# A change to a kernel

A Trainium2 kernel in Tile for eight cores. Each change is traced through the code before it is run; then its result is given, and at the end why.

## The inputs

From the reference program:

~~~python
D_MODEL = 1024
BATCH = 1
SEQ = 1024
DEPTH = 2
N_A_LAYERS = DEPTH // 2
N_B_LAYERS = DEPTH - N_A_LAYERS
M_EXPAND = 2
M_D_INNER = M_EXPAND * D_MODEL
M_HEADDIM = 64
M_HEADS = M_D_INNER // M_HEADDIM
M_GROUPS = 4
M_D_STATE = 128
M_D_CONV = 4
M_CHUNK = 128
M_CONV_DIM = M_D_INNER + 2 * M_GROUPS * M_D_STATE
M_IN_DIM = 2 * M_D_INNER + 2 * M_GROUPS * M_D_STATE + M_HEADS
SB_HEAD_DIM = 64
SB_HEADS = D_MODEL // SB_HEAD_DIM
SB_WIDTH = SB_HEADS * SB_HEAD_DIM
SB_BLOCK = 128
EPS = 1e-6
kernel_name = 'yoco_mamba2_stickbreaking_adaln'
_drawn_inputs = setup_float32
def setup_float32(seed: int = 0) -> dict:
    key = jax.random.key(0)
    ks = jax.random.split(key, 24)
    f32 = jnp.float32
    def nrm(k, shape, fan_in, mult=1.0):
        return jax.random.normal(k, shape, f32) * (mult * fan_in ** -0.5)
    def gain(k, shape):
        return 1.0 + 0.05 * jax.random.normal(k, shape, f32)
    def small(k, shape):
        return 0.01 * jax.random.normal(k, shape, f32)
    x = jax.random.normal(ks[0], (BATCH, SEQ, D_MODEL), f32)
    c = jax.random.normal(ks[1], (BATCH, D_MODEL), f32)
    ada_w = nrm(ks[2], (DEPTH, D_MODEL, 3 * D_MODEL), D_MODEL, 0.5)
    ada_b = small(ks[3], (DEPTH, 3 * D_MODEL))
    norm_g = gain(ks[4], (DEPTH, D_MODEL))
    m_in_w = nrm(ks[5], (N_A_LAYERS, D_MODEL, M_IN_DIM), D_MODEL)
    m_conv_w = nrm(ks[6], (N_A_LAYERS, M_D_CONV, M_CONV_DIM), M_D_CONV)
    m_conv_b = small(ks[7], (N_A_LAYERS, M_CONV_DIM))
    dt0 = jnp.exp(jax.random.uniform(ks[8], (N_A_LAYERS, M_HEADS), f32,
                                     np.log(1e-3).astype(np.float32), np.log(1e-1).astype(np.float32)))
    m_dt_bias = dt0 + jnp.log(-jnp.expm1(-dt0))
    m_a_log = jnp.log(jax.random.uniform(ks[9], (N_A_LAYERS, M_HEADS), f32, 1.0, 16.0))
    m_d = 1.0 + 0.1 * jax.random.normal(ks[10], (N_A_LAYERS, M_HEADS), f32)
    m_norm_g = gain(ks[11], (N_A_LAYERS, M_D_INNER))
    m_out_w = nrm(ks[12], (N_A_LAYERS, M_D_INNER, D_MODEL), M_D_INNER)
    kv_ada_w = nrm(ks[13], (D_MODEL, 2 * D_MODEL), D_MODEL, 0.5)
    kv_ada_b = small(ks[14], (2 * D_MODEL,))
    kv_norm_g = gain(ks[15], (D_MODEL,))
    kv_w = nrm(ks[16], (D_MODEL, 2 * SB_WIDTH), D_MODEL)
    sb_in_w = nrm(ks[17], (N_B_LAYERS, D_MODEL, 2 * SB_WIDTH), D_MODEL)
    sb_out_w = nrm(ks[18], (N_B_LAYERS, SB_WIDTH, D_MODEL), SB_WIDTH)
    final_g = gain(ks[19], (D_MODEL,))
    return {'x': x, 'c': c, 'ada_w': ada_w, 'ada_b': ada_b, 'norm_g': norm_g,
            'm_in_w': m_in_w, 'm_conv_w': m_conv_w, 'm_conv_b': m_conv_b,
            'm_dt_bias': m_dt_bias, 'm_a_log': m_a_log, 'm_d': m_d,
            'm_norm_g': m_norm_g, 'm_out_w': m_out_w,
            'kv_ada_w': kv_ada_w, 'kv_ada_b': kv_ada_b, 'kv_norm_g': kv_norm_g, 'kv_w': kv_w,
            'sb_in_w': sb_in_w, 'sb_out_w': sb_out_w, 'final_g': final_g}
def setup_float32(seed=0):
    import zlib
    import numpy as np
    out = dict(_drawn_inputs(seed))
    spreads = {}
    factors = {'ada_b': 4.536,
     'm_conv_b': 8.0,
     'm_d': 2.99,
     'm_norm_g': 3.998,
     'kv_ada_b': 8.0,
     'kv_norm_g': 7.829}
    for name, (base, spread) in spreads.items():
        noise = np.random.default_rng([zlib.crc32(name.encode()), seed]).standard_normal(out[name].shape)
        drawn = base * np.exp(spread * noise) if base else spread * noise
        out[name] = __import__('jax').numpy.asarray(drawn.astype(out[name].dtype))
    for name, factor in factors.items():
        out[name] = (out[name] * factor).astype(out[name].dtype)
    return out
def setup_inputs():
    return {k: jnp.asarray(v).astype(jnp.bfloat16) for k, v in setup_float32(0).items()}
~~~

## The kernel

This version passes the check below. Parts that the changes do not touch are left out, as marked.

~~~python
import itertools
from contextlib import ExitStack
import concourse.bass as bass
from concourse import mybir
from concourse.libnrt import PhysicalAddress
from concourse.replica_groups import get_dma_mask_from_physical, logical_to_physical_core_id
BF = mybir.dt.bfloat16
F32 = mybir.dt.float32
F16 = mybir.dt.float16
ACT = mybir.ActivationFunctionType
ALU = mybir.AluOpType
GROUPS = [list(range(8))]
EPS = 1e-6
NLE = "natural_log_exp_and_others"
SILU = "silu_and_others"
SPLUS = "softplus"
def input_shard_spec():
    eight = ("core_a", "core_b", "hbm")
    return {
        "c": (None, eight),
        "ada_w": (None, eight, None),
        "kv_ada_w": (eight, None),
    }
def kernel(tc, ins, outs):
    with tc.manual_schedule(engines={mybir.EngineType.Activation}):
        body(tc, ins, outs)
def interleave(*gens):
    live = [[g, n] for g, n in gens]
    while live:
        for item in list(live):
            for _ in range(item[1]):
                try:
                    next(item[0])
                except StopIteration:
                    live.remove(item)
                    break
def run(g):
    for _ in g:
        pass
def body(tc, ins, outs):
    nc = tc.nc
    out = outs[0]
    pid = nc.partition_id()
    grp = pid // 2
    V, S, P, T = nc.vector, nc.scalar, nc.gpsimd, nc.tensor
    es = ExitStack()
    with es:
        cst = es.enter_context(tc.sbuf_pool(name="cst", bufs=1))
        ps = es.enter_context(tc.psum_pool(name="ps", bufs=1))
        esa = ExitStack()
        pa = esa.enter_context(tc.sbuf_pool(name="pa", bufs=1))
        def psum(shape, dt=F32, tag="mm"):
            return ps.tile(shape, dt, tag=tag, bufs={"mm": 3, "pac": 2, "aux": 1, "tr": 2}[tag], name=tag)
        def sb(shape, dt=BF, name=None, pool=None):
            return (pool or cst).tile(shape, dt, name=name)
        def tt(o, a, b, op, eng=None):
            return (eng or V).tensor_tensor(out=o, in0=a, in1=b, op=op)
        def act(o, i, f, **kw):
            return S.activation(out=o, in_=i, func=f, **kw)
        def mm(o, l, r, st, sp, **kw):
            return T.matmul(o, l, r, start=st, stop=sp, **kw)
        def exchange(dst, src, nm, repeat=None, rearrange=None):
            with tc.collective(replica_groups=GROUPS, shared_outs=[dst], sems=1, stream=nm) as cc:
                (s,) = cc.sems
                inc = cc.remote_dma_broadcast_einops(dst, src, remote_sem=s, repeat=repeat, rearrange=rearrange)
                cc.wait_inc(s, inc, acquire=[dst])
        def gather_on_rank0(dst, src, nm):
            with tc.collective(replica_groups=GROUPS, shared_outs=[dst], sems=1, stream=nm) as cc:
                (sem,) = cc.sems
                for arm in tc.SwitchCoreId([mybir.EngineType.Pool]):
                    rank = arm.logical % 8
                    phys = [logical_to_physical_core_id(arm.logical - rank + r, arm.node_id_4) for r in range(8)]
                    to = PhysicalAddress.from_phys(phys[0], node_id=arm.node_id_4)
                    masks = [get_dma_mask_from_physical(p, phys[0]) for p in phys]
                    cc.remote_dma(dst[:, rank, :], src, remote_sem=sem, pid=to.pnc, routing_id=to.rid, dma_engine_mask=masks[rank])
                    if rank == 0:
                        cc.wait_inc(sem, sum(bin(m).count("1") for m in masks), acquire=[dst])
        def pair_share(dst, src, nm):
            with tc.collective(replica_groups=GROUPS, shared_outs=[dst], sems=1, stream=nm) as cc:
                (sem,) = cc.sems
                for arm in tc.SwitchCoreId([mybir.EngineType.Pool]):
# ... lines 82 to 84 left out
                    for r in (rank, rank ^ 1):
# ... lines 86 to 88 left out
                        inc += bin(get_dma_mask_from_physical(phys[r], phys[rank])).count("1")
                    cc.wait_inc(sem, inc, acquire=[dst])
        pe = esa.enter_context(tc.sbuf_pool(name="pe", bufs=1))
        ccol = sb([128, 1], BF, "ccol")
        xnat = sb([128, 1024], BF, "xnat", pe)
        adaA = sb([128, 2048], BF, "adaA", pe)
        adaB = sb([128, 6144], BF, "adaB", pa)
        prm = [sb([64, 128], BF, f"prm{i}", pe) for i in range(2)]
        S.dma_start(out=ccol[:], in_=ins["c"].rearrange("a p -> p a"))
        nc.sync.dma_start(out=adaA[:], in_=ins["ada_w"][0, :, 0:2048])
        for q in range(2):
            nc.sync.dma_start(out=xnat[64 * q:64 * q + 64, :], in_=ins["x"][0][bass.ds(pid * 64 + 512 * q, 64), :])
        nc.sync.dma_start(out=prm[0][0:48, :], in_=ins["ada_b"].rearrange("l (a p) -> (l a) p", p=128))
        nc.sync.dma_start(out=prm[0][48:64, :], in_=ins["norm_g"].rearrange("l (a p) -> (l a) p", p=128))
        cwr = ins["m_conv_w"][0]
        bc0 = grp * 128 + (pid % 2) * 512
        conv_cols = [pid * 256, pid * 256 + 128, bc0 + 2048]
        rows = [
            (0, ins["kv_ada_b"].rearrange("(a p) -> a p", p=128), 16),
            (16, ins["kv_norm_g"].rearrange("(a p) -> a p", p=128), 8),
            (24, ins["m_norm_g"].rearrange("l (a p) -> (l a) p", p=128), 16),
            (40, ins["final_g"].rearrange("(a p) -> a p", p=128), 8),
        ] + [(48 + 4 * i, cwr[:, bass.ds(c0, 128)], 4) for i, c0 in enumerate(conv_cols)]
        mw = ins["m_in_w"][0].rearrange("(k p) n -> p k n", p=128)
        wBCD = pa.tile([128, 8, 132], BF, name="wBCD")
        wX = pa.tile([128, 8, 256], BF, name="wX")
        wZ = pa.tile([128, 8, 256], BF, name="wZ")
        nc.sync.dma_start(out=wBCD[:, :, 0:128], in_=mw[:, :, bass.ds(bc0 + 4096, 128)])
        for r0, src, n in rows:
# ... lines 118 to 129 left out
        ident = sb([128, 128], BF, "ident")
        ones = sb([128, 128], BF, "ones")
        nones = sb([128, 128], F16, "nones")
        smask = sb([128, 128], BF, "smask")
        o1024 = sb([128, 128], BF, "o1024")
        o512 = sb([128, 128], BF, "o512")
        triU = sb([128, 128], BF, "triU")
        ntriI = sb([128, 128], F16, "ntriI")
        epsc = sb([128, 1], F32, "epsc")
# ... lines 139 to 143 left out
        P.affine_select(out=ident[:], in_=ones[:], pattern=[[1, 128]], compare_op=ALU.is_equal, fill=0.0, base=0, channel_multiplier=-1)
        P.affine_select(out=triU[:], in_=ones[:], pattern=[[1, 128]], compare_op=ALU.is_ge, fill=0.0, base=0, channel_multiplier=-1)
        ntriU = sb([128, 128], BF, "ntriU")
        P.affine_select(out=ntriU[:], in_=nones[:], pattern=[[1, 128]], compare_op=ALU.is_ge, fill=0.0, base=0, channel_multiplier=-1)
        P.affine_select(out=ntriI[:], in_=nones[:], pattern=[[-1, 128]], compare_op=ALU.is_ge, fill=0.0, base=0, channel_multiplier=1)
        P.memset(smask[:], 0.0)
        P.affine_select(out=smask[:], in_=smask[:], pattern=[[1, 128]], compare_op=ALU.is_gt, fill=-1e30, base=0, channel_multiplier=-1)
        nmask = sb([128, 4, 128], BF, "nmask")
        P.memset(nmask[:], 0.0)
        P.affine_select(out=nmask[:], in_=nmask[:], pattern=[[0, 4], [1, 128]], compare_op=ALU.is_ge, fill=-1e30, base=0, channel_multiplier=-1)
        S.preload_act_table_set(SILU)
        cact = sb([128, 1], BF, "cact")
        act(cact[:], ccol[:], ACT.Silu)
        S.preload_act_table_set(NLE)
        vec = sb([128, 64], F32, "vec")
        pcol = sb([128, 128], F32, "pcol")
        recs = {}
        def ada_part(src, lo, n, nm):
            pt = psum([128, n], F32, "pac")
            for i in range(n):
                mm(pt[:, i:i + 1], src[:, i * 128:(i + 1) * 128], cact[:], True, True)
            part = sb([128, n], F32, "part" + nm)
            V.tensor_copy(out=part[:], in_=pt[:])
            rec = recs[nm] = sb([128, 8, n], F32, "rec" + nm)
            exchange(rec[:], part[:], "ada" + nm, repeat="R p f -> S p R f")
            if nm == "a":
                V.tensor_copy(out=wX[0:1, 0, 0:1], in_=part[0:1, 0:1])
                load_late()
            with tc.high_priority():
                V.tensor_reduce(out=vec[:, lo:lo + n], in_=rec[:].rearrange("p r f -> p f r"), axis=mybir.AxisListType.X, op=ALU.add)
                tt(vec[:, lo:lo + n], vec[:, lo:lo + n], pcol[:, lo:lo + n], ALU.add)
        def warm(n, src):
            pw = psum([128, 512], tag="pac")
            for _ in range(n):
                mm(pw[:], ident[:], src, True, True)
        def mk_gs(scale_lo, g_lo, nm):
            t = sb([128, 8], F32, "gs" + nm)
            V.scalar_tensor_tensor(out=t[:], in0=vec[:, scale_lo:scale_lo + 8], scalar=1.0, in1=pcol[:, g_lo:g_lo + 8], op0=ALU.add, op1=ALU.mult)
            return t
        xT = sb([128, 2, 8, 64], BF, "xT")
        px = psum([128, 8, 128], BF, "aux")
        for j in range(8):
            T.transpose(px[:, j, :], xnat[:, j * 128:(j + 1) * 128], ident[:])
        for q in range(2):
            V.tensor_copy(out=xT[:, q], in_=px[:, :, 64 * q:64 * q + 64])
        def norm_T(src, pool, nm):
            sq = pool.tile([128, 8, 64], BF, name="sq" + nm)
            tt(sq[:], src, src, ALU.mult)
            pm = psum([128, 64], F32, "aux")
            for j in range(8):
                mm(pm[:], o1024[:], sq[:, j, :], j == 0, j == 7)
            r = pool.tile([128, 64], F32, name="r" + nm)
            act(r[:], pm[:], ACT.Ln, bias=epsc[:])
            act(r[:], r[:], ACT.Exp, scale=-0.5)
            return r
        def bc8(r):
            return r[:].unsqueeze(1).broadcast_to([128, 8, 64])
        def gather_T(src, dst, nm):
            for j in range(0, 8, 4):
                exchange(dst[j // 4][:], src[:, j:j + 4, :], f"g{nm}{j}", repeat="R p j t -> S p j R t")
        hA = [[cst.tile([128, 4, 8, 64], BF, name=f"hA{q}{i}") for i in range(2)] for q in range(2)]
        xn = [sb([128, 8, 64], BF, f"xn{q}") for q in range(2)]
        pp = psum([128, 2, 64], BF, "tr")
        T.transpose(pp[:, 0, :], prm[0][:], ident[0:64, 0:64])
        V.tensor_copy(out=pcol[:, 0:48], in_=pp[:, 0, 0:48])
        V.tensor_copy(out=pcol[:, 64:80], in_=pp[:, 0, 48:64])
        for q in range(2):
            r = rx = norm_T(xT[:, q], cst, f"x{q}")
            tt(xn[q][:], xT[:, q], bc8(r), ALU.mult)
        wsrc = sb([128, 512], BF, "wsrc", pe)
        V.memset(wsrc[:], 0.0)
        V.tensor_copy(out=wsrc[0:1, 0:1], in_=rx[0:1, 0:1])
        with tc.high_priority():
            ada_part(adaA, 0, 16, "a")
            gsA = mk_gs(8, 64, "A")
            for q in range(2):
# ... lines 220 to 224 left out
                gather_T(xn[q], hA[q], f"x{q}")
        warm(7, wsrc[:])
        warm(4, xn[0][:].rearrange("p j t -> p (j t)"))
        V.tensor_copy(out=wZ[0:1, 0, 0:1], in_=xn[1][0:1, 7, 0:1])
        nc.sync.dma_start(out=wZ[:], in_=mw[:, :, bass.ds(pid * 256, 256)])
        pp2 = psum([128, 64], BF, "tr")
        T.transpose(pp2[:, 0:60], prm[1][0:60], ident[0:60, 0:60])
        V.tensor_copy(out=pcol[:, 48:64], in_=pp2[:, 0:16])
        V.tensor_copy(out=pcol[:, 80:124], in_=pp2[:, 16:60])
        cwf = pcol[:, 112:124].rearrange("p (i j) -> p i j", i=3)
        def cols(h, k, t0, n):
            return h[k // 4][:, k % 4, t0 // 64:(t0 + n) // 64, :].rearrange("p a t -> p (a t)")
        def gated(t, ap):
            P.tensor_copy(out=t[0:1, 0, 0:1], in_=ap)
        wO = pa.tile([128, 16, 1024], BF, name="wO")
# ... lines 240 to 242 left out
        wG = sb([128, 8, 128], BF, "wG")
        wF = sb([128, 8, 1024], BF, "wF")
        kvw = ins["kv_w"].rearrange("(k p) n -> p k n", p=128)
        sbw = ins["sb_in_w"][0].rearrange("(k p) n -> p k n", p=128)
        adaB6 = adaB[:].rearrange("p (a b) -> p a b", a=6)
        pins = {}
        def after(nm, cond=True):
            return tc.issue_after(pins[nm].ins) if cond else ExitStack()
        def mk_shift(lo, nm):
            t = sb([128, 8], BF, "sh" + nm)
            pins["sh"] = V.tensor_copy(out=t[:], in_=vec[:, lo:lo + 8])
            return t
        def col_bias(pt, w, c0, sh):
            for k in range(8):
                mm(pt, w[:, k, c0:c0 + 128], sh[:, k:k + 1], k == 0, k == 7)
        def row_bias(pt, w, c0, n, sh):
            for k in range(8):
                mm(pt, sh[:, k:k + 1].broadcast_to([128, 128]), w[:, k, c0:c0 + n], k == 0, k == 7)
        dbias = sb([128, 4], F32, "dbias")
        V.tensor_copy(out=dbias[:], in_=dtb)
        aneg = sb([128, 4], F32, "aneg")
        act(aneg[:], alog, ACT.Exp)
        V.tensor_scalar(out=aneg[:], in0=aneg[:], scalar1=-1.0, scalar2=None, op0=ALU.mult)
# ... lines 266 to 270 left out
        V.tensor_copy(out=mng[:], in_=pcol[:, 88:104])
        cbf = sb([128, 3], F32, "cbf")
        V.tensor_copy(out=cbf[:], in_=cb[:])
        tmp = esa.enter_context(tc.sbuf_pool(name="tmp", bufs=2, reuse_waits="tile"))
        dt = sb([128, 8, 4], F32, "dt")
        am = sb([128, 8, 4], BF, "am")
# ... lines 277 to 280 left out
        def dt_stage(q):
# ... lines 282 to 287 left out
            raw = tmp.tile(b, F32, name="raw")
            tt(raw[:], pdt[:], dbias[:].unsqueeze(1).broadcast_to(b), ALU.add)
            yield
            ax = tmp.tile(b, F32, name="ax")
# ... lines 292 to 306 left out
        u = [pa.tile([128, 1028], BF, name=f"u{i}") for i in range(3)]
        for i in range(3):
            V.memset(u[i][:, 0:3], 0.0)
        xbc = [pa.tile([128, 1024], BF, name=f"xbc{i}") for i in range(3)]
        bc = [pa.tile([128, 2, 512], BF, name=f"bc{q}") for q in range(2)]
        sz = pa.tile([128, 8, 256], BF, name="sz")
        wsel = {0: (wX, 0), 1: (wX, 128), 2: (wBCD, 0)}
        accs = {}
        def inproj_xbc(q, order=(2, 0, 1)):
            for i in order:
# ... lines 317 to 322 left out
                acc = tmp.tile([128, 512], F32, name=f"acc{q}{i}", bufs=1)[:]
# ... lines 324 to 329 left out
        def silu_xbc(q, tiles):
            hs = slice(512 * q, 512 * q + 512)
            for i in tiles:
                act(xbc[i][:, hs], accs[q, i], ACT.Silu)
                if i == 2:
                    pair_share(bc[q][:], xbc[i][:, hs], f"bc{q}")
        def z_stage(q):
            for c in range(4):
                pt = psum([128, 256])
                for k in range(8):
                    pins["z"] = mm(pt[:], cols(hA[q], k, c * 128, 128), wZ[:, k, :], k == 0, k == 7)
                if c == 0:
                    yield
                act(sz[:, 4 * q + c, :], pt[:], ACT.Silu)
                if c == 1:
                    yield
        b4 = [128, 4, 128]
        yT = [pa.tile([128, 8, 2, 64], BF, name=f"yT{q}") for q in range(2)]
        state = [None, None]
        sd = {}
        def ssd_a(c):
            ts = slice(c * 128, c * 128 + 128)
            BT, CT = (bc[c // 4][:, i, c % 4 * 128:c % 4 * 128 + 128] for i in range(2))
            pac2 = psum(b4, tag="pac")
            for h in range(4):
                mm(pac2[:, h, :], am[:, c, h:h + 1].broadcast_to([128, 128]), triU[:], h == 0, False, skip_group_check=True)
            mm(pac2[:], ntriU[:], am[:, c, :].unsqueeze(2).broadcast_to(b4), False, False, skip_group_check=True)
            mm(pac2[:], ident[:], nmask[:], False, True, skip_group_check=True)
            psc = psum([128, 128], F32, "aux")
            with after("z", c < 2):
                mm(psc[:], BT, CT, True, True)
            ptr = psum([128, 3, 128], BF, "tr")
            T.transpose(ptr[:, 0, :], xbc[0][:, ts], ident[:])
            T.transpose(ptr[:, 1, :], xbc[1][:, ts], ident[:])
            T.transpose(ptr[:, 2, :], BT, ident[:])
            L = tmp.tile(b4, BF, name="L", bufs=3)
            act(L[:], pac2[:], ACT.Exp)
            sc = tmp.tile([128, 128], BF, name="sc", bufs=3)
            S.copy(sc[:], psc[:])
            xdt = tmp.tile([128, 4, 64], BF, name="xdt", bufs=4)
            with after("sh", c < 2):
                tt(xdt[:], ptr[:, 0:2, :].rearrange("p a (b c) -> p (a b) c", b=2), dt[:, c, :].unsqueeze(2).broadcast_to([128, 4, 64]), ALU.mult)
            Bn = xw = None
            if c < 7:
                Bn = tmp.tile([128, 128], BF, name="Bn", bufs=3)
                S.copy(Bn[:], ptr[:, 2, :])
                xw = tmp.tile([128, 4, 64], BF, name="xw", bufs=3)
                tt(xw[:], xdt[:], wend[:, c, :].unsqueeze(2).broadcast_to([128, 4, 64]), ALU.mult, eng=P)
            sd[c] = [L, sc, xdt, Bn, xw]
        def ssd_b(c):
# ... lines 380 to 389 left out
            if c < 7:
                st2 = tmp.tile([128, 4, 64], BF, name="st", bufs=2)
                S.copy(st2[:], pso[:, 0])
                if c < 6:
                    sdc = tmp.tile([128, 4, 64], BF, name="sdc")
# ... lines 395 to 398 left out
            if c > 0:
                yo = tmp.tile([128, 4, 64], BF, name="yo")
                tt(yo[:], pso[:, 1], eac[:, c, :].unsqueeze(2).broadcast_to([128, 4, 64]), ALU.mult)
            M = tmp.tile(b4, BF, name="M")
# ... lines 403 to 405 left out
        def ssd_c(c):
# ... lines 407 to 413 left out
            for h in range(4):
                mm(py[:, h, :], M[:, h, :], xdt[:, h, :], False, h == 3, skip_group_check=True)
            yn = tmp.tile([128, 256], BF, name="yn")
            tt(yn[:], py[:].rearrange("p a b -> p (a b)"), sz[:, c, :], ALU.mult)
            sd[c] = yn
        def ssd_d(c):
            yn = sd.pop(c)
            q, cc = c // 4, c % 4
            pty = psum([128, 2, 128], BF, "tr")
            for ct in range(2):
                T.transpose(pty[:, ct, :], yn[:, ct * 128:(ct + 1) * 128], ident[:])
            S.copy(yT[q][:, 2 * cc:2 * cc + 2].rearrange("p s a t -> p a s t"), pty[:].rearrange("p a (s t) -> p a s t", s=2))
        def ssd():
            ssd_a(0)
            ssd_a(1)
            ssd_b(0)
            for c in range(8):
                if c < 7:
                    ssd_b(c + 1)
                yield
                if c < 6:
                    ssd_a(c + 2)
                yield
                ssd_c(c)
                if c > 0:
                    ssd_d(c - 1)
                yield
            ssd_d(7)
        yall = [sb([128, 8, 2, 64], BF, f"yall{q}") for q in range(2)]
        x1T = [sb([128, 8, 64], F32, f"x1T{q}") for q in range(2)]
        hB = hA
        rowx = []
        def row_stage(q):
# ... lines 447 to 449 left out
            sq = tmp.tile([128, 4, 4, 64], BF, name="ysq")
            with after("yb", q == 1):
                tt(sq[:], ya, ya, ALU.mult)
            yb = tmp.tile([128, 4, 4, 64], BF, name="yb")
# ... lines 454 to 460 left out
            r = tmp.tile([128, 4, 64], F32, name="yr")
            act(r[:], pm[:], ACT.Ln, bias=epsc[:])
            rb = tmp.tile([128, 4, 64], BF, name="yrb")
# ... lines 464 to 475 left out
            for i, po in enumerate(pos):
                n = 4
                ds = slice(n * i, n * i + n)
                t = tmp.tile([128, n, 64], F32, name="x1m")
# ... lines 480 to 483 left out
            xn = tmp.tile([128, 8, 64], BF, name="xn1")
            tt(xn[:], x1T[q][:], bc8(r), ALU.mult)
            rowx.append(xn[:].rearrange("p j t -> p (j t)"))
            gather_T(xn, hB[q], f"y{q}")
            yield
        def layer2_weights():
            gsK = mk_gs(56, 80, "K")
            shK = mk_shift(48, "K")
            gsQ = mk_gs(32, 72, "Q")
            shQ = mk_shift(24, "Q")
            pb2 = psum([128, 3], F32, "tr")
            for i, (w, sh) in enumerate([(wK, shK), (wQ, shQ), (wG, shQ)]):
                col_bias(pb2[:, i:i + 1], w, 0, sh)
            V.tensor_copy(out=kqb[:], in_=pb2[:])
            pvb = psum([128, 128], F32, "tr")
            row_bias(pvb[:], wV, 0, 128, shK)
            V.tensor_copy(out=vbias[:], in_=pvb[:])
            yield
            for k in range(8):
                for w, gs in ((wK, gsK), (wQ, gsQ)):
                    tc.keep_in_program_order(P.tensor_scalar(out=w[:, k, :], in0=w[:, k, :], scalar1=gs[:, k:k + 1], scalar2=None, op0=ALU.mult))
                yield
            for w, gs in ((wV, gsK), (wG, gsQ)):
                for k in range(8):
                    act(w[:, k, :], w[:, k, :], ACT.Copy, scale=gs[:, k:k + 1])
                yield
        L2 = {"K": wK, "Q": wQ, "V": wV, "G": wG}
        kqb = sb([128, 3], F32, "kqb")
        vbias = sb([128, 128], F32, "vbias")
        kT = sb([128, 2, 1024], BF, "kT")
        for h in range(2):
            P.memset(kT[64 - 64 * h:128 - 64 * h, h, :], 0.0)
        qT = sb([128, 1024], BF, "qT")
        sg = sb([128, 1024], BF, "sg")
        vn = sb([128, 8, 128], BF, "vn")
        def kq_stage(q):
            for nm in "KQ":
                pt = psum([128, 512], tag="pac")
                for k in range(8):
                    mm(pt[:], L2[nm][:, k, :], cols(hB[q], k, 0, 512), k == 0, k == 7)
                hs = slice(q * 512, q * 512 + 512)
                if nm == "K":
                    for h in range(2):
                        hp = slice(64 * h, 64 * h + 64)
                        V.tensor_scalar(out=kT[hp, h, hs], in0=pt[hp], scalar1=kqb[hp, 0:1], scalar2=None, op0=ALU.add)
                else:
                    V.tensor_scalar(out=qT[:, hs], in0=pt[:], scalar1=kqb[:, 1:2], scalar2=0.125, op0=ALU.add, op1=ALU.mult)
                yield
        def g_stage(q):
            pt = psum([128, 512], tag="pac")
            for k in range(8):
                mm(pt[:], L2["G"][:, k, :], cols(hB[q], k, 0, 512), k == 0, k == 7)
            V.tensor_scalar(out=graw[:, q * 512:q * 512 + 512], in0=pt[:], scalar1=kqb[:, 2:3], scalar2=None, op0=ALU.add)
        def g_silu(q):
            hs = slice(q * 512, q * 512 + 512)
            e = at.tile([128, 512], F32, name="ge", bufs=2)
            V.tensor_scalar(out=e[:], in0=graw[:, hs], scalar1=-1.0, scalar2=80.0, op0=ALU.mult, op1=ALU.min)
            act(e[:], e[:], ACT.Exp)
            act(e[:], e[:], ACT.Ln, bias=1.0)
            act(e[:], e[:], ACT.Exp, scale=-1.0)
            tt(sg[:, hs], e[:], graw[:, hs], ALU.mult)
        def v_stage(q):
            for c in range(4):
                pt = psum([128, 128], tag="tr")
                for k in range(8):
                    mm(pt[:], cols(hB[q], k, c * 128, 128), L2["V"][:, k, :], k == 0, k == 7)
                tt(vn[:, 4 * q + c, :], pt[:], vbias[:], ALU.add)
                yield
        sp, SS = {}, {}
        def rng(q, i):
            return max(0, i * 128 - 512 * q)
        def logits(q, i, st_only):
            c0 = rng(q, i)
            pts = []
            for h in range(2):
                pt = psum([128, 512], tag="mm" if st_only else next(banks))
                mm(pt[:, 0:512 - c0], kT[:, h, i * 128:i * 128 + 128], qT[:, 512 * q + c0:512 * q + 512], True, st_only, skip_group_check=True)
                pts.append(pt)
            return pts
        def sp_stage(q, at):
            for i in range(4 * q + 3, -1, -1):
                n = 512 - rng(q, i)
                for h, pt in enumerate(logits(q, i, True)):
                    key = (q, h, i)
                    sp[key] = at.tile([128, n], F16, name=f"sp{q}{h}{i}")
                    act(sp[key][:], pt[:, 0:n], ACT.Softplus)
                    if i >= 4 * q:
                        P.affine_select(out=sp[key][:, 0:128], in_=sp[key][:, 0:128], pattern=[[1, 128]], compare_op=ALU.is_gt, fill=0.0, base=0, channel_multiplier=-1)
                    if i == 4 * q + 3:
                        continue
                    up = (q, h, i + 1)
                    if i == 4 * q + 2:
                        SS[key] = sp[up]
                        continue
                    w1 = 512 - rng(q, i + 1)
                    w2 = SS[up].shape[1]
                    t = at.tile([128, w1], F16, name=f"ss{q}{h}{i}")
                    if w1 > w2:
                        V.tensor_copy(out=t[:, 0:w1 - w2], in_=sp[up][:, 0:w1 - w2])
                    tt(t[:, w1 - w2:], sp[up][:, w1 - w2:], SS[up][:], ALU.add)
                    SS[key] = t
                yield
        og = [sb([128, 8, 64], BF, f"og{q}") for q in range(2)]
        banks = itertools.cycle(["mm", "tr", "mm", "tr", "mm", "aux"])
        def exp_stage(q, at):
            po = [psum([128, 512], F32, "pac"), psum([128, 512], F32, "pac")]
            last = 4 * q + 3
            aa = {}
            def pv(lo, hi):
                for i in range(lo, hi):
                    c0 = rng(q, i)
                    for h in range(2):
                        hp = slice(64 * h, 64 * h + 64)
                        mm(po[h][hp, c0:512], vn[:, i, hp], aa[i, h][:, 0:512 - c0], i == 0, i == last, skip_group_check=True)
            for i in range(last + 1):
                c0 = rng(q, i)
                n = 512 - c0
                for h, pt in enumerate(logits(q, i, False)):
                    key = (q, h, i)
                    a = aa[i, h] = at.tile([128, n], BF, name=f"a{q}{h}{i}")
                    w = SS[key].shape[1] if i < last else 0
                    if i >= 4 * q:
                        mm(pt[:, 0:128], ident[:], smask[:], False, False, skip_group_check=True)
                    mm(pt[:, 0:n], ntriI[:], sp[key][:], False, not w, skip_group_check=True)
                    if w:
                        mm(pt[:, n - w:n], nones[:], SS[key][:], False, True, skip_group_check=True)
                    act(a[:, 0:n], pt[:, 0:n], ACT.Exp)
                if i == 6:
                    pv(0, 4)
                yield
            pv(4 * q, last + 1)
            for h in range(2):
                hp = slice(64 * h, 64 * h + 64)
                tt(og[q][hp].rearrange("p s t -> p (s t)"), po[h][hp, :], sg[hp, q * 512:q * 512 + 512], ALU.mult)
        outr = out[0].rearrange("(q r t) f -> q t r f", q=2, r=8)
        def final_stage(q, at):
            oall = at.tile([128, 8, 64], BF, name=f"oall{q}")
            exchange(oall[:], og[q][:], f"o{q}", rearrange="R p S t -> S p R t")
            yield
            x2 = at.tile([128, 8, 64], BF, name=f"x2{q}")
            pos = [psum([128, 8 // (q + 1), 64]) for _ in range(q + 1)]
            for d in range(8):
                po = pos[d * (q + 1) // 8][:, d % (8 // (q + 1)), :]
                for k in range(8):
                    mm(po, wF[:, k, d * 128:(d + 1) * 128], oall[:, k, :], k == 0, k == 7)
            yield
            ptf = psum([64, 8, 128], BF, "tr")
            for i, po in enumerate(pos):
                n = 8 // (q + 1)
                ds = slice(n * i, n * i + n)
                t = at.tile([128, n, 64], F32, name=f"x2m{q}{i}")
                tt(t[:], po[:], vec[:, 40 + n * i:40 + n * i + n].unsqueeze(2).broadcast_to([128, n, 64]), ALU.mult)
                tt(x2[:, ds, :], t[:], x1T[q][:, ds, :], ALU.add)
                for d in range(n * i, n * i + n):
                    T.transpose(ptf[:, d, :], x2[:, d, :], ident[:])
            yield
            sq = at.tile([64, 1024], BF, name=f"sq{q}")
            ss = at.tile([64, 1], F32, name=f"ssq{q}")
            flat = ptf[:].rearrange("p a b -> p (a b)")
            act(sq[:], flat, ACT.Square, accum_out=ss[:])
            act(ss[:], ss[:], ACT.Ln, scale=1.0 / 1024, bias=epsc[0:64])
            act(ss[:], ss[:], ACT.Exp, scale=-0.5)
            ob = at.tile([64, 1024], BF, name=f"ob{q}")
            for e in range(2):
                hs = slice(512 * e, 512 * e + 512)
                V.scalar_tensor_tensor(out=ob[:, hs], in0=flat[:, hs], scalar=ss[:], in1=fgB[:, hs], op0=ALU.mult, op1=ALU.mult)
            for e in range(2):
                hs = slice(512 * e, 512 * e + 512)
                gather_on_rank0(fin[q][:, e], ob[:, hs], f"f{q}{e}")
                nc.sync.dma_start(out=outr[q][:, :, hs], in_=fin[q][:, e])
            yield
        def ada_loads():
            ready = hA[1][1][0:1, 0, 0, 0:1]
            for i in (0, 1, 4):
                gated(adaB6[:, i:i + 1, :], ready)
            nc.sync.dma_start(out=adaB[:, 0:1024], in_=ins["ada_w"][0, :, 2048:3072])
            nc.sync.dma_start(out=adaB[:, 1024:4096], in_=ins["ada_w"][1])
            nc.sync.dma_start(out=adaB[:, 4096:6144], in_=ins["kv_ada_w"][:])
        def layer2_loads():
            for t, src in [
                (wK, kvw[:, :, bass.ds(pid * 128, 128)]),
                (wV, kvw[:, :, bass.ds(pid * 128 + 1024, 128)]),
                (wQ, sbw[:, :, bass.ds(pid * 128, 128)]),
                (wG, sbw[:, :, bass.ds(pid * 128 + 1024, 128)]),
            ]:
                gated(t, adaB[0:1, 4096:4097])
                nc.sync.dma_start(out=t[:], in_=src)
        def out_loads():
            for t, src in [
                (wO, ins["m_out_w"][0].rearrange("(k p) n -> p k n", p=128)),
                (wF, ins["sb_out_w"][0].rearrange("(k p) n -> p k n", p=128)),
            ]:
                gated(t, bc[1][0:1, 0, 0:1])
                nc.sync.dma_start(out=t[:], in_=src)
        def steps(g, n):
            for _ in range(n):
                next(g, None)
# ... lines 681 to 685 left out
        PEO = {mybir.EngineType.PE}
# ... lines 687 to 704 left out
        silu_xbc(0, (2,))
        steps(z0, 2)
        silu_xbc(0, (0, 1))
        run(z0)
        silu_xbc(1, (2,))
        steps(z1, 2)
        silu_xbc(1, (0, 1))
        run(z1)
        l2 = layer2_weights()
        steps(l2, 1)
        es2.close()
        out_loads()
        S.preload_act_table_set(NLE)
        g, r0, r1 = ssd(), row_stage(0), row_stage(1)
        for i in range(15):
            steps(g, 1)
            if i % 3 == 0 and i:
                steps(l2, 1)
        steps(r0, 1)
        run(g)
        steps(l2, 4)
        steps(r1, 1)
        steps(r0, 1)
        run(l2)
        steps(r0, 1)
        steps(r1, 1)
        run(r0)
        run(r1)
        run(kq_stage(0))
        esa.close()
        at = es.enter_context(tc.sbuf_pool(name="at", bufs=1, reuse_waits="tile"))
        fin = [at.tile([64, 2, 8, 512], BF, name=f"fin{q}") for q in range(2)]
        graw = at.tile([128, 1024], F32, name="graw")
        fgB = at.tile([64, 1024], BF, name="fgB")
        nc.sync.dma_start(out=fgB[:], in_=ins["final_g"][:].unsqueeze(0).broadcast_to([64, 1024]))
        for q in range(2):
            P.tensor_copy(out=fin[q][0:1, 0, 0, 0:1], in_=hA[1][1][0:1, 0, 0, 0:1])
            nc.sync.dma_start(out=fin[q][:].rearrange("t e r f -> t e (r f)").rearrange("t e (r f) -> t e r f", f=1024), in_=ins["sb_out_w"][0][512 * q:512 * q + 512, :].rearrange("(t e r) f -> t e r f", e=2, r=4))
        S.preload_act_table_set(SPLUS)
        run(sp_stage(0, at))
        run(kq_stage(1))
        run(sp_stage(1, at))
        for q in range(2):
            run(v_stage(q))
            g_stage(q)
        S.preload_act_table_set(NLE)
        x0, x1, f0, f1 = exp_stage(0, at), exp_stage(1, at), final_stage(0, at), final_stage(1, at)
        steps(x0, 2)
        g_silu(0)
        run(x0)
        steps(f0, 1)
        steps(x1, 2)
        g_silu(1)
        run(x1)
        steps(f1, 1)
        steps(f0, 2)
        steps(f1, 1)
        run(f0)
        run(f1)
~~~

## The check

Each version is built for the chip and then run in the instruction-level simulator with its race detector on. The run must end, and the outputs must be finite and agree with the reference within bounds. A version can fail by a data race, a semaphore race, a deadlock, NaN or inf, wrong values, a read of memory that it has not written, or a refusal by the build. The simulator fills memory that was never written with NaN and refuses most reads of bytes that still belong to an earlier tile. Tile gives a tile its slot at its first write; tiles of one tag take their slots in the order in which the code first writes them, while other ready work may be reordered; a deadlock over slots is found when the kernel is built.

## Change 1, to the kernel above

~~~diff
--- before.py
+++ after.py
@@ -96,8 +96,8 @@
         prm = [sb([64, 128], BF, f"prm{i}", pe) for i in range(2)]
         S.dma_start(out=ccol[:], in_=ins["c"].rearrange("a p -> p a"))
         nc.sync.dma_start(out=adaA[:], in_=ins["ada_w"][0, :, 0:2048])
-        for q in range(2):
-            nc.sync.dma_start(out=xnat[64 * q:64 * q + 64, :], in_=ins["x"][0][bass.ds(pid * 64 + 512 * q, 64), :])
+        for s in range(4):
+            nc.sync.dma_start(out=xnat[32 * s:32 * s + 32, :], in_=ins["x"][0][bass.ds(pid * 32 + 256 * s, 32), :])
         nc.sync.dma_start(out=prm[0][0:48, :], in_=ins["ada_b"].rearrange("l (a p) -> (l a) p", p=128))
         nc.sync.dma_start(out=prm[0][48:64, :], in_=ins["norm_g"].rearrange("l (a p) -> (l a) p", p=128))
         cwr = ins["m_conv_w"][0]
@@ -158,6 +158,7 @@
         vec = sb([128, 64], F32, "vec")
         pcol = sb([128, 128], F32, "pcol")
         recs = {}
+        pins = {}
         def ada_part(src, lo, n, nm):
             pt = psum([128, n], F32, "pac")
             for i in range(n):
@@ -172,10 +173,10 @@
             with tc.high_priority():
                 V.tensor_reduce(out=vec[:, lo:lo + n], in_=rec[:].rearrange("p r f -> p f r"), axis=mybir.AxisListType.X, op=ALU.add)
                 tt(vec[:, lo:lo + n], vec[:, lo:lo + n], pcol[:, lo:lo + n], ALU.add)
-        def warm(n, src):
-            pw = psum([128, 512], tag="pac")
+        def warm(n, src, tag="pac"):
+            pw = psum([128, 512], tag=tag)
             for _ in range(n):
-                mm(pw[:], ident[:], src, True, True)
+                pins["w"] = mm(pw[:], ident[:], src, True, True)
         def mk_gs(scale_lo, g_lo, nm):
             t = sb([128, 8], F32, "gs" + nm)
             V.scalar_tensor_tensor(out=t[:], in0=vec[:, scale_lo:scale_lo + 8], scalar=1.0, in1=pcol[:, g_lo:g_lo + 8], op0=ALU.add, op1=ALU.mult)
@@ -200,8 +201,8 @@
             return r[:].unsqueeze(1).broadcast_to([128, 8, 64])
         def gather_T(src, dst, nm):
             for j in range(0, 8, 4):
-                exchange(dst[j // 4][:], src[:, j:j + 4, :], f"g{nm}{j}", repeat="R p j t -> S p j R t")
-        hA = [[cst.tile([128, 4, 8, 64], BF, name=f"hA{q}{i}") for i in range(2)] for q in range(2)]
+                exchange(dst[j // 4][:], src[:, j:j + 4, :].rearrange("p j (s t) -> p j s t", s=2), f"g{nm}{j}", repeat="R p j s t -> S p j s R t")
+        hA = [[cst.tile([128, 4, 2, 8, 32], BF, name=f"hA{q}{i}") for i in range(2)] for q in range(2)]
         xn = [sb([128, 8, 64], BF, f"xn{q}") for q in range(2)]
         pp = psum([128, 2, 64], BF, "tr")
         T.transpose(pp[:, 0, :], prm[0][:], ident[0:64, 0:64])
@@ -233,7 +234,7 @@
         V.tensor_copy(out=pcol[:, 80:124], in_=pp2[:, 16:60])
         cwf = pcol[:, 112:124].rearrange("p (i j) -> p i j", i=3)
         def cols(h, k, t0, n):
-            return h[k // 4][:, k % 4, t0 // 64:(t0 + n) // 64, :].rearrange("p a t -> p (a t)")
+            return h[k // 4][:, k % 4].rearrange("p s r t -> p (s r t)")[:, t0:t0 + n]
         def gated(t, ap):
             P.tensor_copy(out=t[0:1, 0, 0:1], in_=ap)
         wO = pa.tile([128, 16, 1024], BF, name="wO")
@@ -245,7 +246,6 @@
         kvw = ins["kv_w"].rearrange("(k p) n -> p k n", p=128)
         sbw = ins["sb_in_w"][0].rearrange("(k p) n -> p k n", p=128)
         adaB6 = adaB[:].rearrange("p (a b) -> p a b", a=6)
-        pins = {}
         def after(nm, cond=True):
             return tc.issue_after(pins[nm].ins) if cond else ExitStack()
         def mk_shift(lo, nm):
@@ -337,7 +337,7 @@
             for c in range(4):
                 pt = psum([128, 256])
                 for k in range(8):
-                    pins["z"] = mm(pt[:], cols(hA[q], k, c * 128, 128), wZ[:, k, :], k == 0, k == 7)
+                    mm(pt[:], cols(hA[q], k, c * 128, 128), wZ[:, k, :], k == 0, k == 7)
                 if c == 0:
                     yield
                 act(sz[:, 4 * q + c, :], pt[:], ACT.Silu)
@@ -351,17 +351,19 @@
             ts = slice(c * 128, c * 128 + 128)
             BT, CT = (bc[c // 4][:, i, c % 4 * 128:c % 4 * 128 + 128] for i in range(2))
             pac2 = psum(b4, tag="pac")
-            for h in range(4):
-                mm(pac2[:, h, :], am[:, c, h:h + 1].broadcast_to([128, 128]), triU[:], h == 0, False, skip_group_check=True)
+            with after("l2", c == 2):
+                for h in range(4):
+                    mm(pac2[:, h, :], am[:, c, h:h + 1].broadcast_to([128, 128]), triU[:], h == 0, False, skip_group_check=True)
             mm(pac2[:], ntriU[:], am[:, c, :].unsqueeze(2).broadcast_to(b4), False, False, skip_group_check=True)
             mm(pac2[:], ident[:], nmask[:], False, True, skip_group_check=True)
             psc = psum([128, 128], F32, "aux")
-            with after("z", c < 2):
+            with after("l2", c < 2):
                 mm(psc[:], BT, CT, True, True)
             ptr = psum([128, 3, 128], BF, "tr")
-            T.transpose(ptr[:, 0, :], xbc[0][:, ts], ident[:])
-            T.transpose(ptr[:, 1, :], xbc[1][:, ts], ident[:])
-            T.transpose(ptr[:, 2, :], BT, ident[:])
+            with after("l2", c < 2):
+                T.transpose(ptr[:, 0, :], xbc[0][:, ts], ident[:])
+                T.transpose(ptr[:, 1, :], xbc[1][:, ts], ident[:])
+                T.transpose(ptr[:, 2, :], BT, ident[:])
             L = tmp.tile(b4, BF, name="L", bufs=3)
             act(L[:], pac2[:], ACT.Exp)
             sc = tmp.tile([128, 128], BF, name="sc", bufs=3)
@@ -422,7 +424,8 @@
             pty = psum([128, 2, 128], BF, "tr")
             for ct in range(2):
                 T.transpose(pty[:, ct, :], yn[:, ct * 128:(ct + 1) * 128], ident[:])
-            S.copy(yT[q][:, 2 * cc:2 * cc + 2].rearrange("p s a t -> p a s t"), pty[:].rearrange("p a (s t) -> p a s t", s=2))
+            s0, r0 = cc // 2, 4 * (cc % 2)
+            S.copy(yT[q][:, r0:r0 + 4, :, 32 * s0:32 * s0 + 32].rearrange("p r a t -> p a r t"), pty[:].rearrange("p a (r t) -> p a r t", r=4))
         def ssd():
             ssd_a(0)
             ssd_a(1)
@@ -491,12 +494,13 @@
             shK = mk_shift(48, "K")
             gsQ = mk_gs(32, 72, "Q")
             shQ = mk_shift(24, "Q")
-            pb2 = psum([128, 3], F32, "tr")
+            pb2 = psum([128, 3], F32)
             for i, (w, sh) in enumerate([(wK, shK), (wQ, shQ), (wG, shQ)]):
                 col_bias(pb2[:, i:i + 1], w, 0, sh)
             V.tensor_copy(out=kqb[:], in_=pb2[:])
-            pvb = psum([128, 128], F32, "tr")
+            pvb = psum([128, 128], F32)
             row_bias(pvb[:], wV, 0, 128, shK)
+            warm(4, wsrc[:], "aux")
             V.tensor_copy(out=vbias[:], in_=pvb[:])
             yield
             for k in range(8):
@@ -583,7 +587,6 @@
                     tt(t[:, w1 - w2:], sp[up][:, w1 - w2:], SS[up][:], ALU.add)
                     SS[key] = t
                 yield
-        og = [sb([128, 8, 64], BF, f"og{q}") for q in range(2)]
         banks = itertools.cycle(["mm", "tr", "mm", "tr", "mm", "aux"])
         def exp_stage(q, at):
             po = [psum([128, 512], F32, "pac"), psum([128, 512], F32, "pac")]
@@ -614,46 +617,92 @@
             pv(4 * q, last + 1)
             for h in range(2):
                 hp = slice(64 * h, 64 * h + 64)
-                tt(og[q][hp].rearrange("p s t -> p (s t)"), po[h][hp, :], sg[hp, q * 512:q * 512 + 512], ALU.mult)
-        outr = out[0].rearrange("(q r t) f -> q t r f", q=2, r=8)
-        def final_stage(q, at):
-            oall = at.tile([128, 8, 64], BF, name=f"oall{q}")
-            exchange(oall[:], og[q][:], f"o{q}", rearrange="R p S t -> S p R t")
-            yield
-            x2 = at.tile([128, 8, 64], BF, name=f"x2{q}")
-            pos = [psum([128, 8 // (q + 1), 64]) for _ in range(q + 1)]
+                tt(og[0][hp].rearrange("p r (s t) -> p s r t", s=2), po[h][hp, :].rearrange("p (s r t) -> p s r t", s=2, r=8),
+                   sg[hp, 0:512].rearrange("p (s r t) -> p s r t", s=2, r=8), ALU.mult)
+        qbanks = itertools.cycle(["mm", "tr", "mm"])
+        def exp_quarter(s0, at):
+            po = [psum([128, 256], F32, "pac"), psum([128, 256], F32, "pac")]
+            last = 5 + 2 * s0
+            aa = {}
+            lo = 256 * s0
+            def pv(i0, i1):
+                for i in range(i0, i1):
+                    x0, a = aa[i]
+                    for h in range(2):
+                        hp = slice(64 * h, 64 * h + 64)
+                        mm(po[h][hp, x0:256], vn[:, i, hp], a[:, h, :], i == 0, i == last, skip_group_check=True)
+            for i in range(last + 1):
+                c0 = rng(1, i)
+                x0 = max(0, c0 - lo)
+                n = 256 - x0
+                a = at.tile([128, 2, n], BF, name=f"aq{s0}{i}")
+                aa[i] = (x0, a)
+                pt = psum([128, 2, 256], tag=next(qbanks))
+                for h in range(2):
+                    mm(pt[:, h, x0:], kT[:, h, i * 128:i * 128 + 128], qT[:, 512 + lo + x0:512 + lo + 256], h == 0, False, skip_group_check=True)
+                for h in range(2):
+                    key = (1, h, i)
+                    if lo + x0 == c0 and i >= 4:
+                        mm(pt[:, h, x0:x0 + 128], ident[:], smask[:], False, False, skip_group_check=True)
+                    c1 = rng(1, i + 1)
+                    x1 = max(0, c1 - lo)
+                    w = i < last and x1 < 256
+                    mm(pt[:, h, x0:], ntriI[:], sp[key][:, lo + x0 - c0:lo + 256 - c0], False, h == 1 and not w, skip_group_check=True)
+                    if w:
+                        mm(pt[:, h, x1:], nones[:], SS[key][:, lo + x1 - c1:lo + 256 - c1], False, h == 1, skip_group_check=True)
+                act(a[:], pt[:, :, x0:], ACT.Exp)
+                if i == 5 + s0:
+                    pv(0, 4)
+                yield
+            pv(4, last + 1)
+            for h in range(2):
+                hp = slice(64 * h, 64 * h + 64)
+                tt(og[1 + s0][hp].rearrange("p r t -> p (r t)"), po[h][hp, :], sg[hp, 512 + lo:512 + lo + 256], ALU.mult)
+        outr = out[0].rearrange("(s r t) f -> s t r f", s=4, r=8)
+        def final_stage(j, at):
+            q, n = min(j, 1), 32 if j else 64
+            ts = slice(32 * (j == 2), 32 * (j == 2) + n)
+            oall = at.tile([128, 8, n], BF, name=f"oall{j}")
+            exchange(oall[:], og[j][:], f"o{j}", rearrange="R p S t -> S p R t")
+            yield
+            pos = [psum([128, 4, n]) for _ in range(2)]
             for d in range(8):
-                po = pos[d * (q + 1) // 8][:, d % (8 // (q + 1)), :]
                 for k in range(8):
-                    mm(po, wF[:, k, d * 128:(d + 1) * 128], oall[:, k, :], k == 0, k == 7)
-            yield
-            ptf = psum([64, 8, 128], BF, "tr")
+                    pins[f"f{j}"] = mm(pos[d // 4][:, d % 4, :], wF[:, k, d * 128:(d + 1) * 128], oall[:, k, :], k == 0, k == 7)
+            yield
+            x2 = at.tile([128, 8, n], BF, name=f"x2{j}")
+            sq = at.tile([128, 8, n], BF, name=f"sq{j}")
+            ptf = psum([n, 8, 128], BF, "tr")
+            pss = psum([n, 1], F32, "aux")
             for i, po in enumerate(pos):
-                n = 8 // (q + 1)
-                ds = slice(n * i, n * i + n)
-                t = at.tile([128, n, 64], F32, name=f"x2m{q}{i}")
-                tt(t[:], po[:], vec[:, 40 + n * i:40 + n * i + n].unsqueeze(2).broadcast_to([128, n, 64]), ALU.mult)
-                tt(x2[:, ds, :], t[:], x1T[q][:, ds, :], ALU.add)
-                for d in range(n * i, n * i + n):
+                ds = slice(4 * i, 4 * i + 4)
+                t = at.tile([128, 4, n], F32, name=f"x2m{j}{i}")
+                tt(t[:], po[:], vec[:, 40 + 4 * i:44 + 4 * i].unsqueeze(2).broadcast_to([128, 4, n]), ALU.mult)
+                tt(x2[:, ds, :], t[:], x1T[q][:, ds, ts], ALU.add)
+                act(sq[:, ds, :], x2[:, ds, :], ACT.Square)
+            with after("f2", j == 1):
+                for d in range(8):
+                    mm(pss[:], sq[:, d, :], ones[:, 0:1], d == 0, d == 7)
+                for d in range(8):
                     T.transpose(ptf[:, d, :], x2[:, d, :], ident[:])
             yield
-            sq = at.tile([64, 1024], BF, name=f"sq{q}")
-            ss = at.tile([64, 1], F32, name=f"ssq{q}")
+            ss = at.tile([n, 1], F32, name=f"ssq{j}")
             flat = ptf[:].rearrange("p a b -> p (a b)")
-            act(sq[:], flat, ACT.Square, accum_out=ss[:])
-            act(ss[:], ss[:], ACT.Ln, scale=1.0 / 1024, bias=epsc[0:64])
+            act(ss[:], pss[:], ACT.Ln, scale=1.0 / 1024, bias=epsc[0:n])
             act(ss[:], ss[:], ACT.Exp, scale=-0.5)
-            ob = at.tile([64, 1024], BF, name=f"ob{q}")
+            ob = at.tile([n, 1024], BF, name=f"ob{j}")
             for e in range(2):
                 hs = slice(512 * e, 512 * e + 512)
-                V.scalar_tensor_tensor(out=ob[:, hs], in0=flat[:, hs], scalar=ss[:], in1=fgB[:, hs], op0=ALU.mult, op1=ALU.mult)
+                V.scalar_tensor_tensor(out=ob[:, hs], in0=flat[:, hs], scalar=ss[:], in1=fgB[0:n, hs], op0=ALU.mult, op1=ALU.mult)
             for e in range(2):
                 hs = slice(512 * e, 512 * e + 512)
-                gather_on_rank0(fin[q][:, e], ob[:, hs], f"f{q}{e}")
-                nc.sync.dma_start(out=outr[q][:, :, hs], in_=fin[q][:, e])
+                gather_on_rank0(fin[j][:, e], ob[:, hs], f"f{j}{e}")
+                for s0 in ((0, 1) if j == 0 else (j + 1,)):
+                    p0 = 32 * s0 if j == 0 else 0
+                    nc.sync.dma_start(out=outr[s0][:, :, hs], in_=fin[j][p0:p0 + 32, e])
             yield
         def ada_loads():
-            ready = hA[1][1][0:1, 0, 0, 0:1]
+            ready = hA[1][1][0:1, 0, 0, 0, 0:1]
             for i in (0, 1, 4):
                 gated(adaB6[:, i:i + 1, :], ready)
             nc.sync.dma_start(out=adaB[:, 0:1024], in_=ins["ada_w"][0, :, 2048:3072])
@@ -712,6 +761,7 @@
         run(z1)
         l2 = layer2_weights()
         steps(l2, 1)
+        pins["l2"] = pins["w"]
         es2.close()
         out_loads()
         S.preload_act_table_set(NLE)
@@ -733,13 +783,16 @@
         run(kq_stage(0))
         esa.close()
         at = es.enter_context(tc.sbuf_pool(name="at", bufs=1, reuse_waits="tile"))
-        fin = [at.tile([64, 2, 8, 512], BF, name=f"fin{q}") for q in range(2)]
+        fin = [at.tile([64 if j == 0 else 32, 2, 8, 512], BF, name=f"fin{j}") for j in range(3)]
+        og = [at.tile([128, 8, 64 if j == 0 else 32], BF, name=f"og{j}") for j in range(3)]
         graw = at.tile([128, 1024], F32, name="graw")
         fgB = at.tile([64, 1024], BF, name="fgB")
         nc.sync.dma_start(out=fgB[:], in_=ins["final_g"][:].unsqueeze(0).broadcast_to([64, 1024]))
-        for q in range(2):
-            P.tensor_copy(out=fin[q][0:1, 0, 0, 0:1], in_=hA[1][1][0:1, 0, 0, 0:1])
-            nc.sync.dma_start(out=fin[q][:].rearrange("t e r f -> t e (r f)").rearrange("t e (r f) -> t e r f", f=1024), in_=ins["sb_out_w"][0][512 * q:512 * q + 512, :].rearrange("(t e r) f -> t e r f", e=2, r=4))
+        for j in range(3):
+            n = fin[j].shape[0]
+            P.tensor_copy(out=fin[j][0:1, 0, 0, 0:1], in_=hA[1][1][0:1, 0, 0, 0, 0:1])
+            nc.sync.dma_start(out=fin[j][:].rearrange("t e r f -> t (e r f)").rearrange("t (k f) -> t k f", f=1024),
+                              in_=ins["sb_out_w"][0][0:8 * n, :].rearrange("(t k) f -> t k f", k=8))
         S.preload_act_table_set(SPLUS)
         run(sp_stage(0, at))
         run(kq_stage(1))
@@ -748,16 +801,24 @@
             run(v_stage(q))
             g_stage(q)
         S.preload_act_table_set(NLE)
-        x0, x1, f0, f1 = exp_stage(0, at), exp_stage(1, at), final_stage(0, at), final_stage(1, at)
+        x0, xA, xB = exp_stage(0, at), exp_quarter(0, at), exp_quarter(1, at)
+        f0, fA, fB = (final_stage(j, at) for j in range(3))
         steps(x0, 2)
         g_silu(0)
         run(x0)
         steps(f0, 1)
-        steps(x1, 2)
+        steps(xA, 2)
         g_silu(1)
-        run(x1)
-        steps(f1, 1)
-        steps(f0, 2)
-        steps(f1, 1)
+        run(xA)
+        steps(fA, 1)
+        steps(f0, 1)
+        steps(xB, 3)
+        steps(f0, 1)
+        steps(xB, 1)
         run(f0)
-        run(f1)
+        run(xB)
+        steps(fB, 1)
+        steps(fA, 1)
+        steps(fB, 1)
+        run(fA)
+        run(fB)
~~~

### Trace

1. Hunks, in order.
 - x load: four DMAs of 32 rows into `xnat` instead of two of 64.
 - `pins` is defined earlier. `warm` takes a tag and records `pins["w"]`.
 - `gather_T` and `hA`: tiles become [128,4,2,8,32]. `cols` flattens them.
 - `pins["z"]` is gone. `ssd_a` pins its matmuls and transposes to "l2".
 - `ssd_d`: new placement in `yT`.
 - `layer2_weights`: `pb2` and `pvb` move from tag tr to mm, and a `warm` runs in aux.
 - `og` moves from `cst` to `at`, as three tiles. `exp_quarter` replaces `exp_stage(1)`.
 - `final_stage` runs over j=0..2, with its sum of squares in `pss` (aux).
 - `fin` is three tiles with a new fill, and the driver order is new.

2. Token layout at the entry. `xnat` partition 32s+t holds row `pid*32+256*s+t`. `xT[:, q]` takes partitions 64q..64q+63, so q=0 holds slabs 0 and 1 and q=1 holds slabs 2 and 3. The gather splits 64 into (s,t) and writes `p j s R t`. Flat column s*256+R*32+t of half q is therefore global token 512q+256s+32R+t, the natural order. `cols` returns `[:, t0:t0+n]` of exactly that, with s, r, t contiguous. The lines of `inproj_xbc` and `dt_stage` that use it are left out. The two `ready` operands index 0,0,0,0:1 on a five-dimensional tile and give [1,1]. Consistent.

3. `ssd_d`. Does each chunk land in its owner's block? Chunk cc holds tokens 128cc..128cc+127 of the half. cc=0 gives s0=0, r0=0; cc=1 gives r0=4; cc=2 gives s0=1, r0=0; cc=3 gives s0=1, r0=4. The target `yT[q][:, r0:r0+4, :, 32*s0:32*s0+32]`, permuted to p a r t, matches `pty` split as (r t) with r=4. The four chunks cover 8 ranks × 64 tokens once. The copy has three free dims, as the old one had. Within a rank the columns are (s,t), the same as `xT` and so `x1T`.

4. "l2" pins. `pins["l2"] = pins["w"]` comes right after `steps(l2, 1)`, in which `warm(4, wsrc[:], "aux")` ran, and `ssd()` is stepped later. The name therefore exists before any use in `ssd_a`. `wsrc` lives in `pe`, entered into `esa`, which closes only after `kq_stage(0)`. It was fully written by `V.memset(wsrc[:], 0.0)`. Could the pins form a cycle? `psc` (aux) follows the warm tile (aux), which has no reader and is released by its own matmuls. `pac2` of c=0,1 is unpinned and uses pac. `pb2` and `pvb` in mm are drained by vector copies that need nothing from `ssd`. No cycle appears in the printed lines.

5. `exp_stage(0)` output. `po` columns are natural tokens (s r t); the target is `og[0]` viewed as p s r t from p r (s t). Shapes are [64,2,8,32] three times, on the same start partitions. The order is right, and the output has three free dims.

6. `exp_quarter`, s0=0: last=5, lo=0.
 - i=0: c0=0, x0=0, n=256. `sp` slice is 0:256, c1=0, `SS` slice 0:256.
 - i=4: c0=0, mask on columns 0:128. c1=128, x1=128, `SS[4]` slice 0:128 of a width-384 tile.
 - i=5: c0=128, x0=128, n=128. Mask at 128:256, `sp` slice 0:128, no `SS`.
 
 Keys 6 and 7 do not reach these columns: `SS[4]`'s first 128 columns are copied from sp of i=5 alone (w1=384, w2=256).

7. s0=1: last=7, lo=256.
 - i=4: lo+x0=256≠0, so no mask. `sp` 256:512, c1=128, `SS` 128:384.
 - i=5: `sp` 128:384, `SS` 0:256.
 - i=6: c0=256, mask at 0:128, `sp` 0:256, x1=128, `SS` 0:128.
 - i=7: x0=128, mask, `sp` 0:128.
 
 All slices fit their widths of 512, 384, 256 and 128.

8. Does sharing one bank between two heads break accumulation? `pt` is [128,2,256] F32, 2 KiB, one bank. Only h=0's logits matmul starts; it clears the bits of the whole bank over all four quadrants. The h=1 logits matmul finds clear bits and overwrites. The Trainium skill's PSUM page allows this idiom: `first_mm` on the first matmul only, groups on disjoint columns. Every later matmul covers only columns already set. Both logits come before either head's additions, and the one stop is the last h=1 matmul. For x0=128, columns 0:128 stay unwritten and `act(a[:], pt[:, :, x0:], ACT.Exp)` skips them.

9. `pv`. s0=0 calls `pv(0,4)` at i=5, then `pv(4,6)`; s0=1 calls it at i=6, then `pv(4,8)`. Each `aa[i]` exists by then. Start at i=0 covers all 256 columns, and each `po[h]` has its own bank. `sg[hp, 512+lo:...]` for q=1 comes from `g_silu(1)`, after two steps of xA and before its end.

10. `final_stage`. For j=1, ts=0:32; for j=2, 32:64, both from `x1T[1]`. `og[j]` [128,8,n] exchanges into `oall[j]` of the same shape. `pss` [n,1] = sum over d of `sq[:, d, :]`ᵀ·`ones[:, 0:1]`. `ones` must be 1.0, because `ident` is selected from it. The sum covers 1024 features and Ln scales by 1/1024. `ptf` [32 or 64,8,128] BF is 2 KiB. The squares are rounded to bf16 before the sum, a small relative error averaged over 1024 terms. `fgB[0:n]` and `epsc[0:n]` start at partition 0.

11. Slots at the tail. fA writes two mm tiles, then fB two, against three slots. Can fB's second be stuck? It needs fA's `pos[0]`, released by fA's vector `tt`, which waits only for fA's matmuls. fA's `pss` and transposes wait for `pins["f2"]`, set by `steps(fB,1)` just before `run(fA)`; the `tt` lines are outside that block. So f2's last matmul ← slot ← fA's `tt` ← fA's matmuls, no loop. ScalarE is in written order: fA's Squares, then its Ln waiting for `pss`, then fB's Squares. Nothing fB's matmuls need stands behind that Ln.

12. Middle of the tail. f0's two mm tiles plus xB's i=0 fill mm; xB's i=2 takes i=0's slot after its Exp, which precedes f0's Squares on ScalarE. f0's `ptf` in tr follows xB's i=1; xB's i=4 uses the other slot. f0's Ln comes after xB's i=3 Exp, whose mm slot does not depend on f0's Ln. The aux tile `pss` is drained by each Ln before the next stage writes it.

13. Output. `outr[s]` is [32,8,1024]; j=0 sends partitions 0:32 to slab 0 and 32:64 to slab 1, j=1 slab 2, j=2 slab 3. The `fin` fill writes all 8192 elements per partition from 8n rows (512 or 256 of 1024). Semaphore totals in `gather_on_rank0` come from masks and not from shapes.

14. Space. `fin` adds 16 KiB, `ob` 2 KiB, `sq` drops 2 KiB, and `og` moves. The `at` tiles sum to about 128,000 bytes and the `cst` tiles to roughly 75,000, near 198 KiB of about 208. Some small tiles are left out, so the margin is not exact but is beyond 5 KiB.

15. Weighing. No fault was found. The riskiest new access is the two-head `pt` bank, closed by `h == 0` as the only start, with disjoint columns. The next is the f2 pin, closed by the `tt` lines standing outside it. The remaining doubts are the five-dimensional einops form and space. The forecast is that the version passes.

Verdict before the run: it passes the check (chance of passing: 82 in 100).

### Result

The version passed the check.

## Why change 1 passed

A near version deadlocked:

~~~text
concourse.bass_interp.DeadlockException: Deadlock detected!
Tile aux_5248 (needed by I-5249, InstMatmult from kernel.py::61) is waiting for a slot of tag 'aux' (without tag= or offset=, a tile's tag is its name) of pool 'ps' (bufs=1); all of that tag's slots are held by aux_5222.
Tile tr_6464 (needed by I-6465, InstMatmult from kernel.py::61) is waiting for a slot of tag 'tr' (without tag= or offset=, a tile's tag is its name) of pool 'ps' (bufs=2); all of that tag's slots are held by tr_5221, tr_6436.
If the tiles on a line above must be live at the same time, raise bufs= for their tag or give some of them another tag.
[cut]
~~~

From that version to this one:

~~~diff
--- before.py
+++ after.py
@@ -620,4 +620,5 @@
                 tt(og[0][hp].rearrange("p r (s t) -> p s r t", s=2), po[h][hp, :].rearrange("p (s r t) -> p s r t", s=2, r=8),
                    sg[hp, 0:512].rearrange("p (s r t) -> p s r t", s=2, r=8), ALU.mult)
+        qbanks = itertools.cycle(["mm", "tr", "mm"])
         def exp_quarter(s0, at):
             po = [psum([128, 256], F32, "pac"), psum([128, 256], F32, "pac")]
@@ -637,5 +638,5 @@
                 a = at.tile([128, 2, n], BF, name=f"aq{s0}{i}")
                 aa[i] = (x0, a)
-                pt = psum([128, 2, 256], tag=next(banks))
+                pt = psum([128, 2, 256], tag=next(qbanks))
                 for h in range(2):
                     mm(pt[:, h, x0:], kT[:, h, i * 128:i * 128 + 128], qT[:, 512 + lo + x0:512 + lo + 256], h == 0, False, skip_group_check=True)
~~~

The tightest place is where `exp_quarter(1, at)` runs between two steps of `f0`. The driver writes `steps(f0, 1)`, which opens `ptf` (tr) and `pss` (aux, one slot); then `steps(xB, 1)`, which is i=3; then `run(f0)`, whose Ln reads `pss`. ScalarE is manually scheduled, so the Exp of i=3 precedes that Ln. If i=3 sat in aux, its Exp would wait for a slot that only the later Ln frees.

In the near version `pt` drew from `banks`, a cycle of six. `exp_stage(0)` draws 8 and xA 6, so xB starts at 14 mod 6 = 2 and its i=3 draws entry 5, "aux". The message fits: likely `aux_5222` is f0's `pss`, `tr_5221` its `ptf`, and `aux_5248` the `pt` of i=3. `tr_6464` and `tr_6436` are then likely i=7 and i=5, stuck behind the same Ln.

`qbanks` has three entries and no aux. xA draws 6, so xB's i=3 draws "mm". An mm slot is freed by an earlier Exp or by f0's vector `tt`, none of which needs f0's Ln. The deciding rule, from the code and the message: a one-slot tag may not be needed by an Exp placed before its holder's reader on an engine kept in written order.

The trace in hindsight. The forecast was right. Step 12 decided it: it put f0's Ln after "xB's i=3 Exp, whose mm slot does not depend on f0's Ln", which is the exact edge the near version broke, though step 1 never listed `qbanks` and step 15 ranked other places higher.

The slot sums recount: 128,000 bytes in `at` without `ssq`, and the `SS` slices of steps 6 and 7.

In step 12 "xB's i=2 takes i=0's slot" is a guess, since f0's `pos` tiles may free first; either way no loop arises. Step 10's `ones` and part of step 14's total rest on left-out lines. The pass settles step 15's doubts about space and the five-dimensional exchange for the build and simulator; no chip run is shown.

To carry over. When generators that share rotating PSUM tags are interleaved on an engine kept in written order, count the draws to find which tag each trip gets. Then check that no trip takes a one-slot tag between the holder's first write and its reader in that order.
